# A change to a kernel

A Trainium2 kernel in raw Bass for eight cores. Each change is traced through the code before it is run; then its result is given, and at the end why.

## The inputs

From the reference program:

~~~python
D_MODEL = 1024
BATCH = 2
SEQ = 8192
DEPTH = 1
CHUNK = 64
MIX_WIDTH = D_MODEL
A_WIDTH = MIX_WIDTH // 2
B_WIDTH = MIX_WIDTH - A_WIDTH
GMLP_BLOCK = 128
A_HEADS = 4
A_HEAD_DIM = A_WIDTH // A_HEADS
CONV_WIDTH = 31
FFN_HIDDEN = ((8 * D_MODEL + 3 * 256 - 1) // (3 * 256)) * 256
IN_WIDTH = 2 * A_WIDTH + 2 * B_WIDTH
RMS_EPS = 1e-6
LN_EPS = 1e-5
def setup_inputs(seed: int = 0) -> dict:
    key = jax.random.key(seed)
    ks = jax.random.split(key, 20)
    f32 = jnp.float32
    d = D_MODEL
    inp = {}
    inp['x'] = jax.random.normal(ks[0], (BATCH, SEQ, d), f32)
    inp['norm1_g'] = 1.0 + 0.05 * jax.random.normal(ks[1], (d,), f32)
    inp['w_in'] = jax.random.normal(ks[2], (d, IN_WIDTH), f32) * d ** -0.5
    inp['gmlp_ln_g'] = 1.0 + 0.05 * jax.random.normal(ks[3], (A_WIDTH,), f32)
    inp['gmlp_ln_b'] = 0.02 * jax.random.normal(ks[4], (A_WIDTH,), f32)
    inp['gmlp_w_s'] = jax.random.normal(ks[5], (A_HEADS, GMLP_BLOCK, GMLP_BLOCK), f32) * GMLP_BLOCK ** -0.5
    inp['gmlp_b_s'] = 1.0 + 0.1 * jax.random.normal(ks[6], (A_HEADS, GMLP_BLOCK), f32)
    inp['conv_w'] = jax.random.normal(ks[7], (CONV_WIDTH, B_WIDTH), f32) * CONV_WIDTH ** -0.5
    inp['conv_b'] = 0.02 * jax.random.normal(ks[8], (B_WIDTH,), f32)
    inp['conv_ln_g'] = 1.0 + 0.05 * jax.random.normal(ks[9], (B_WIDTH,), f32)
    inp['conv_ln_b'] = 0.02 * jax.random.normal(ks[10], (B_WIDTH,), f32)
    inp['w_out'] = jax.random.normal(ks[11], (MIX_WIDTH, d), f32) * MIX_WIDTH ** -0.5
    inp['norm2_g'] = 1.0 + 0.05 * jax.random.normal(ks[12], (d,), f32)
    inp['w_gate'] = jax.random.normal(ks[13], (d, FFN_HIDDEN), f32) * d ** -0.5
    inp['w_up'] = jax.random.normal(ks[14], (d, FFN_HIDDEN), f32) * d ** -0.5
    inp['w_down'] = jax.random.normal(ks[15], (FFN_HIDDEN, d), f32) * FFN_HIDDEN ** -0.5
    inp['final_norm_g'] = 1.0 + 0.05 * jax.random.normal(ks[16], (d,), f32)
    return inp
~~~

## The kernel

This version passes the check below. Parts that the changes do not touch are left out, as marked.

~~~python
import numpy as np
from contextlib import ExitStack
import concourse.bass as bass
import concourse.mybir as mybir
from concourse.bass_utils import run_bass_kernel_spmd
F32 = mybir.dt.float32
BF16 = mybir.dt.bfloat16
AF = mybir.ActivationFunctionType
ALU = mybir.AluOpType
NCORES = 8
D = 1024
TOK = 2048
NT = TOK // 128
NG = 4
FH = 2816
PORTIONS = [5, 5, 4, 4, 4]
NP = len(PORTIONS)
OFFS = [sum(PORTIONS[:p]) for p in range(NP + 1)]
NPC = max(PORTIONS)
HEAD = 2
UNITS = [(p, g) for p in range(NP - 2) for g in range(NG)] + [(p, g) for p in (NP - 2, NP - 1) for g in range(NG - 1)]
UNITS += [(NP - 2, NG - 1), (NP - 1, NG - 1)]
NU = len(UNITS)
CHUNKS = [sum(PORTIONS[p] for p, _ in UNITS[:ui]) for ui in range(NU + 1)]
FINAL = 4 * (NU - 5)
LAST = [(NU - 2, c) for c in range(PORTIONS[NP - 2])] + [(NU - 1, c) for c in range(PORTIONS[NP - 1])]
HALO = 32
CW = 31
QUADS = 8
HSC = 540
RMS_EPS = 1e-6
LN_EPS = 1e-5
C_LG, C_LB, C_CB, C_GT, C_LNB, C_CWQ, C_ID, C_ID32 = 0, 4, 8, 12, 16, 20, 148, 276
C_END = 308
SEMS = (
    "d_cpk", "d_g1", "d_xh", "d_x0", "d_x1", "d_x2", "d_x3", "d_wb0", "d_wb1", "d_wb2", "d_wb3", "d_wv0", "d_wv1", "d_wu", "d_wst", "d_bs", "d_wout",
    "d_g2", "d_g3", "d_wa_0", "d_wa_1", "d_wb_0", "d_wb_1", "d_wm", "d_wd_0", "d_wd_1", "d_hsth", "d_hst0", "d_hst1", "d_hst2", "d_hst3", "d_hs0", "d_hs1",
    "d_T0", "d_T1", "d_y0", "d_y1", "d_y2", "d_y3", "d_yh",
    "a_warm", "a_bs", "a_sq1", "a_T", "a_gv", "a_gu", "a_th", "a_thh", "a_cT", "a_cn", "a_si", "a_sq2", "a_sl", "a_sq3", "a_lh", "a_std",
    "v_small", "v_grow", "v_cw", "v_wst", "v_ones", "v_bias", "v_xs", "v_glu", "v_gluh", "v_vst", "v_vn", "v_tmp", "v_ya", "v_cst",
    "v_res", "v_act", "v_acc", "v_lh", "v_eps", "v_r3", "v_out",
    "p_T", "p_g", "p_bs", "p_rs", "p_zh", "p_zb", "p_zv", "p_sp", "p_zu", "p_cv", "p_E1", "p_E2", "p_F", "p_gu", "p_dn", "p_lh",
    "g_half", "g_eps", "g_r1", "g_rv", "g_rc", "g_nc", "g_r2", "g_r3",
)
def build_program():
    nc = bass.Bass("TRN2", target_bir_lowering=False)
    def din(name, shape, dt=F32):
        return nc.dram_tensor(name, list(shape), dt, kind="ExternalInput").ap()
    x_d = din("x", [TOK, D])
    xh_d = din("xh", [HALO, D])
    win_d = din("w_in", [128, 4 * 4096])
    wout_d = din("w_out", [8, 128, D])
    wg_d = din("w_gate", [128, FH * 8])
    wu_d = din("w_up", [128, FH * 8])
    wd_d = din("w_down", [128, FH // 128 * D])
    rows_d = din("rows", [128, 3 * D])
    bsb_d = din("bsb", [128, 512])
    cpk_d = din("cpk", [128, C_END])
    wst_d = din("wst", [128, 512])
    y_d = nc.dram_tensor("y", [TOK, D], F32, kind="ExternalOutput").ap()
    h_d = nc.dram_tensor("h_scratch", [512, HALO + TOK], BF16, kind="Internal").ap()
# ... lines 62 to 66 left out
    ARENA_BYTES = 212000
    with ExitStack() as stack:
        arena = stack.enter_context(nc.sbuf_tensor("arena", [128, ARENA_BYTES // 2], BF16))
        psall = stack.enter_context(nc.psum_tensor("psall", [128, 4096], F32))
        s = {n: stack.enter_context(nc.semaphore(n)) for n in SEMS}
        top = [0]
        def place(off, shape, dt):
            n = int(np.prod(shape[1:]))
            ap = arena[:, off // 2:(off + n * (4 if dt == F32 else 2)) // 2]
            if dt == F32:
                ap = ap.bitcast(F32)
            if len(shape) == 3:
                ap = ap.rearrange("p (a b) -> p a b", a=shape[1])
            return ap
        def region(nbytes):
            off = top[0]
            top[0] = off + (nbytes + 63) // 64 * 64
            assert top[0] <= ARENA_BYTES, top[0]
            return off
        def sb(shape, dt):
            return place(region(int(np.prod(shape[1:])) * (4 if dt == F32 else 2)), shape, dt)
        def bank(i, n=512):
            return psall[:, i * 512:i * 512 + n]
        def bank16(i):
            return bank(i).bitcast(BF16)
        xres = sb([128, NT, D], F32)
        o_slot = [region(8192) for _ in range(2)]
        xsT = [place(o, [128, 8, 512], BF16) for o in o_slot]
        cT = [place(o, [128, 4, 512], F32) for o in o_slot]
        o_win = region(32768)
        win_f = place(o_win, [128, 4 * 4096], BF16)
        win_b = win_f[:, 0:8192].rearrange("p (k c n) -> p k c n", k=4, c=8)
        win_v = win_f[:, 8192:12288].rearrange("p (c n) -> p c n", c=8)
        win_u = win_f[:, 12288:16384].rearrange("p (c n) -> p c n", c=8)
        o_wout = region(16384)
        wout_f = place(o_wout, [128, 8 * D], BF16)
        wout = wout_f.rearrange("p (c n) -> p c n", c=8)
        hs = sb([128, 16, HSC], BF16)
        o_cw = region(8192)
        cw = place(o_cw, [128, 16 * QUADS, 32], BF16)
        cpk = sb([128, C_END], F32)
        identb = sb([128, 128], BF16)
# ... lines 109 to 112 left out
        o_xs = region(4096)
        xs = [place(o_xs + 2048 * i, [128, D], BF16) for i in range(2)]
        o_v = region(8192)
        vb = [place(o_v + 2048 * i, [128, 512], F32) for i in range(2)]
        vn = [place(o_v + 4096 + 1024 * j, [128, 512], BF16) for j in range(4)]
        o_u = region(10240)
        uT = [place(o_u + 2048 * i, [128, 512], F32) for i in range(2)]
        tmp = place(o_u + 4096, [128, 512], F32)
        hst = [place(o_u + 6144 + 1024 * i, [128, 512], BF16) for i in range(2)]
        sig = [sb([128, 512], F32) for _ in range(2)]
        junk = sb([128, D], BF16)
        o_out = region(16384)
        yaT = [place(o_out + 4096 * i, [128, 4, 512], BF16) for i in range(2)]
        cn = [place(o_out + 8192 + 1024 * j, [128, 512], BF16) for j in range(4)]
        yTb = place(o_out + 12288, [128, 4, 512], BF16)
        xh = place(o_v, [128, D], F32)
        xsTh = place(o_out + 12288, [128, 8, HALO], BF16)
        wstf = tmp.rearrange("p (h i) -> p h i", h=4)
        bsb = uT[0].rearrange("p (h i) -> p h i", h=4)
        ones = uT[1][:, 0:128]
        g1row = place(o_out, [128, D], F32)
        bsrow = place(o_out + 4096, [128, 512], F32)
        sigh = place(o_out + 8192, [128, 128], F32)
        hsth = place(o_out + 8704, [128, 128], BF16)
        hst2 = cn[2:4]
        hnT = [xsT[0], place(o_v, [128, 8, 512], BF16), xsT[1], place(o_cw, [128, 8, 512], BF16)]
        o_ffn = [o_win, o_wout]
        wgb = [place(o, [128, NPC * 1024], BF16) for o in o_ffn]
        wub = [place(o + NPC * 2048, [128, NPC * 1024], BF16) for o in o_ffn]
        wdb = [place(o + NPC * 4096, [128, NPC * D], BF16) for o in o_ffn]
        actT = [place(o_u + 5120 * i, [128, NPC, 512], BF16) for i in range(2)]
        sl = sig
        g3row = place(o_xs, [128, D], F32)
        ot = [place(o_out + 4096 * i, [128, D], F32) for i in range(4)]
        identf = cpk[:, C_ID:C_ID + 128]
        ss1, ss2, ss3 = stats[:, 0:17], stats[:, 17:33], stats[:, 33:49]
        r1, r2, r3 = stats[:, 49:66], stats[:, 66:82], stats[:, 82:98]
        mvv, mvc = stats[:, 98:130], stats[:, 130:162]
        rv, rc = stats[:, 162:178], stats[:, 178:194]
        bnv = [stats[:, 194 + 6 * i:200 + 6 * i] for i in range(2)]
        bnc = [stats[:, 206 + 6 * i:212 + 6 * i] for i in range(2)]
        eps = [stats[:, 218 + i:219 + i] for i in range(2)]
        nc_ = stats[:, 224:240]
        half = stats[:, 220:221]
        ss3h = stats[:, 221:222]
        ss3e = stats[:, 222:223]
        std = stats[:, 223:224]
        HALO_N = 4
        def tile_of(t):
            return t if t < 4 else t + 1
        def dma_T(n):
            return s[f"d_T{n % 2}"], 16 * ((n - HALO_N - 1) // 2 + 1)
        def glu_of(g, k):
            return 4 * g + k
        def staging(m):
            if m in (2, 3):
                return hst2[m - 2], s[f"d_hst{m}"], 16
            return hst[m % 2], s[f"d_hst{m % 2}"], 16 * ((m - 4) // 2 + 2 if m >= 4 else 1)
        def load_count(p):
            return p // 2 + 1
        ZB_BANKS = [(2, 3), (4, 5), (2, 3), (4, 5)]
        ZV_BANKS = [2, 3, 4, 5]
        E1_BANKS = [6, 7, 0, 1]
        E2_BANKS = [6, 6, 7, 7]
        SP_BANKS = [0, 1, 0, 1]
        ZU_BANKS = [2, 3, 2, 3]
        F_BANKS = [4, 6, 4, 6]
        F3_BANKS = [0, 6, 0, 6]
        PG_BANKS, PU_BANKS = [2, 3], [4, 5]
        PD_BANKS = [6, 0]
        def sync_program(sp):
            def load_x_first(t):
                sp.dma_start(out=xres[:, t, :], in_=x_v[:, t, :]).then_inc(s[f"d_x{t}"], 16)
# ... lines 186 to 193 left out
            sp.dma_start(out=wstf[:], in_=wst_d.rearrange("p (h i) -> p h i", h=4)).then_inc(s["d_wst"], 16)
            def load_x(t):
                sp.dma_start(out=xres[:, t, :], in_=x_v[:, t, :]).then_inc(s[f"d_x{t % 4}"], 16)
            def store_h(g, k):
                m = glu_of(g, k)
                lo = HALO + 512 * g
                sp.wait_ge(s["v_glu"], m + 1)
                buf, done, _ = staging(m)
                sp.dma_start(out=h_d[128 * k:128 * k + 128, lo:lo + 512], in_=buf).then_inc(done, 16)
            def load_hs(g, hf):
                for k in (2 * hf, 2 * hf + 1):
                    _, done, value = staging(glu_of(g, k))
                    sp.wait_ge(done, value)
                if g == 0:
                    sp.wait_ge(s["d_hsth"], 16)
                else:
                    sp.wait_ge(s["p_cv"], 4 * (g - 1) + 2 * hf + 2)
                for sh in range(4):
                    lo = 512 * g + HALO - 28 - sh
                    sp.dma_start(out=hs[32 * sh:32 * sh + 32, 8 * hf:8 * hf + 8, :],
                                 in_=h_v[:, 8 * hf:8 * hf + 8, lo:lo + HSC]).then_inc(s[f"d_hs{hf}"], 16)
            def transpose_tile(n):
                sp.wait_ge(s["v_xs"], n + 1)
                if n <= NT:
                    g, j = (n - 1) // 4, (n - 1) % 4
                    out = xsT[g % 2]
                    if g >= 2:
                        sp.wait_ge(s["p_E1"], 4 * (g - 1))
                else:
                    g, j = (n - 1 - NT) // 4, (n - 1) % 4
                    out = hnT[g]
                    if g != 1:
                        sp.wait_ge(s["p_E1"], {0: 12, 2: 16, 3: 16}[g])
                    else:
                        sp.wait_ge(s["p_sp"], 16)
                sp.dma_start_transpose(out=out[:, :, 128 * j:128 * j + 128], in_=xs[n % 2]).then_inc(s[f"d_T{n % 2}"], 16)
            sp.wait_ge(s["d_wb1"], 16)
            sp.wait_ge(s["a_sq1"], 4)
            for k in range(4):
                load_x(4 + k)
            store_h(0, 0)
            store_h(0, 1)
            sp.wait_ge(s["v_gluh"], 1)
            sp.dma_start(out=h_d[:, 0:HALO].rearrange("(k c) t -> c k t", c=128),
                         in_=hsth.rearrange("p (k t) -> p k t", k=4)).then_inc(s["d_hsth"], 16)
            store_h(0, 2)
            transpose_tile(tile_of(4))
            store_h(0, 3)
            transpose_tile(tile_of(5))
            transpose_tile(tile_of(6))
            transpose_tile(tile_of(7))
            load_hs(0, 0)
            load_hs(0, 1)
            for g in range(1, NG):
                if g == NG - 1:
                    sp.wait_ge(s["v_xs"], NT + 1)
                    sp.dma_start(out=grow[:], in_=rows_d[:, D:2 * D]).then_inc(s["d_g2"], 16)
                store_h(g, 0)
                if g == NG - 1:
                    transpose_tile(1 + NT)
                store_h(g, 1)
                if g < NG - 1:
                    for k in range(4):
                        sp.wait_ge(s["a_sq1"], tile_of(4 * g + k) + 1)
                        load_x(4 * g + 4 + k)
                load_hs(g, 0)
                store_h(g, 2)
                if g == NG - 1:
                    transpose_tile(1 + NT + 1)
                store_h(g, 3)
                if g == NG - 1:
                    transpose_tile(1 + NT + 2)
                transpose_tile(1 + NT + 3 if g == NG - 1 else tile_of(4 * g + 4))
                load_hs(g, 1)
                if g < NG - 1:
                    for j in range(1, 4):
                        transpose_tile(tile_of(4 * g + 4 + j))
            for t in range(4, NT):
                transpose_tile(1 + NT + t)
            for n in range(2 * NT - 1, 2 * NT + 1):
                sp.wait_ge(*dma_T(n))
            sp.dma_start(out=g3row[:], in_=rows_d[:, 2 * D:3 * D]).then_inc(s["d_g3"], 16)
            for t in range(NT - 1):
                sp.wait_ge(s["v_out"], t + 1)
                sp.dma_start(out=y_v[:, t, :], in_=ot[t % 4][:]).then_inc(s[f"d_y{t % 4}"], 16)
            sp.wait_ge(s["v_out"], NT)
            sp.dma_start(out=y_v[:, NT - 1, 0:512], in_=ot[3][:, 0:512]).then_inc(s["d_y3"], 16)
            for i in range(4):
                sp.wait_ge(s[f"d_y{i}"], 16 * (NT // 4))
            sp.wait_ge(s["d_yh"], 16)
        def pool_program(gp):
            n_eps = [0]
            def rsqrt(out, var, e, done, npart=128):
                i = n_eps[0] % 2
                gp.tensor_scalar(out=eps[i][0:npart, :], in0=var, scalar1=e, scalar2=1.0, op0=ALU.add,
                                 op1=ALU.mult).then_inc(s["g_eps"], 1)
                n_eps[0] += 1
                gp.wait_ge(s["g_eps"], n_eps[0])
                gp.tensor_tensor(out=out, in0=eps[i][0:npart, :], in1=half[0:npart, :], op=ALU.pow).then_inc(s[done], 1)
            def x_rsqrt(n):
                npart = HALO if n == HALO_N else 128
                gp.wait_ge(s["a_sq1"], n + 1)
                rsqrt(r1[0:npart, n:n + 1], ss1[0:npart, n:n + 1], RMS_EPS, "g_r1", npart)
            def v_rsqrt(t):
                gp.wait_ge(s["v_vst"], t + 1)
                rsqrt(rv[:, t:t + 1], mvv[:, 2 * t + 1:2 * t + 2], LN_EPS, "g_rv")
            def c_rsqrt(t):
                gp.wait_ge(s["v_cst"], t + 1)
                rsqrt(rc[:, t:t + 1], mvc[:, 2 * t + 1:2 * t + 2], LN_EPS, "g_rc")
                gp.wait_ge(s["g_rc"], t + 1)
                gp.tensor_scalar(out=nc_[:, t:t + 1], in0=mvc[:, 2 * t:2 * t + 1], scalar1=rc[:, t:t + 1], scalar2=-1.0,
                                 op0=ALU.mult, op1=ALU.mult).then_inc(s["g_nc"], 1)
            def h_rsqrt(t):
                gp.wait_ge(s["a_sq2"], t + 1)
                rsqrt(r2[:, t:t + 1], ss2[:, t:t + 1], RMS_EPS, "g_r2")
            def y_rsqrt(t):
                gp.wait_ge(s["a_sq3"], t + 1)
                rsqrt(r3[:, t:t + 1], ss3[:, t:t + 1], RMS_EPS, "g_r3")
            def load_gate_up(p):
# ... lines 313 to 318 left out
                for lo, hi, done in parts:
                    if p == 0 and lo == HEAD:
                        gp.wait_ge(s["d_hs1"], 64 * NG)
                    lo, hi = 1024 * lo, 1024 * hi
                    gp.dma_start(out=wgb[b][:, lo:hi], in_=wg_d[:, f0 + lo:f0 + hi]).then_inc(s[done], 16)
                    gp.dma_start(out=wub[b][:, lo:hi], in_=wu_d[:, f0 + lo:f0 + hi]).then_inc(s[done], 16)
            def load_down(p):
                b, n, f0 = p % 2, PORTIONS[p], OFFS[p] * 1024
                if p >= 2:
                    gp.wait_ge(s["p_dn"], 4 * NG * (p - 1))
                gp.dma_start(out=wdb[b][:, 0:1024 * n], in_=wd_d[:, f0:f0 + 1024 * n]).then_inc(s[f"d_wd_{b}"], 16)
            def load_win(lo, hi, done):
                gp.dma_start(out=win_f[:, lo:hi], in_=win_d[:, lo:hi]).then_inc(s[done], 16)
# ... lines 332 to 346 left out
            for i in range(NG):
# ... lines 348 to 356 left out
                if i + 1 < NG:
                    for j in range(4):
                        x_rsqrt(1 + 4 * (i + 1) + j)
                else:
                    gp.wait_ge(s["p_zu"], 4 * NG)
                    load_gate_up(0)
# ... lines 363 to 378 left out
        def tensor_program(pe):
            held = {}
            def wait_bank(*banks):
                for b in banks:
                    if b in held:
                        pe.wait_ge(*held[b])
            def transposes(n, b, npart=128):
                wait_bank(b)
                pe.wait_ge(s["v_xs"], n + 1)
                for dc in range(8):
                    ins = pe.transpose(out=bank16(b)[:, dc * 128:dc * 128 + npart],
                                       in_=xs[n % 2][0:npart, dc * 128:(dc + 1) * 128],
                                       identity=identb[0:npart, 0:npart])
                ins.then_inc(s["p_T"], 1)
                held[b] = (s["a_T"], n + 1)
            def z_b(g, k):
                m = glu_of(g, k)
                pe.wait_ge(s[f"d_wb{k}"], 16)
                bg, ba = ZB_BANKS[k]
                for b, c0 in ((bg, 128), (ba, 0)):
                    wait_bank(b)
                    for dc in range(8):
                        ins = pe.matmul(bank(b), lhsT=win_b[:, k, dc, c0:c0 + 128], rhs=xsT[g % 2][:, dc, :],
                                        start=(dc == 0), stop=(dc == 7))
                    ins.then_inc(s["p_zb"], 1)
                    held[b] = (s["v_glu"], m + 1)
            def z_halo():
                wait_bank(6, 7)
                pe.wait_ge(s["a_T"], HALO_N + 1)
                for k in range(4):
                    pe.wait_ge(s[f"d_wb{k}"], 16)
                    for b, c0 in ((6, 128), (7, 0)):
                        for dc in range(8):
                            ins = pe.matmul(bank(b)[:, HALO * k:HALO * k + HALO], lhsT=win_b[:, k, dc, c0:c0 + 128],
                                            rhs=xsTh[:, dc, :], start=(dc == 0), stop=(dc == 7))
                ins.then_inc(s["p_zh"], 1)
                held[6] = held[7] = (s["v_gluh"], 1)
            def z_v(g, j):
                t, b = 4 * g + j, ZV_BANKS[j]
                wait_bank(b)
                pe.wait_ge(*dma_T(tile_of(t)))
                for dc in range(8):
                    ins = pe.matmul(bank(b), lhsT=xsT[g % 2][:, dc, 128 * j:128 * j + 128], rhs=win_v[:, dc, :],
                                    start=(dc == 0), stop=(dc == 7))
                ins.then_inc(s["p_zv"], 1)
                held[b] = (s["a_gv"], t + 1)
            def spatial(g, h):
                b = SP_BANKS[h]
                wait_bank(b)
                pe.wait_ge(s["v_wst"], 2)
                for j in range(4):
                    pe.wait_ge(s["v_vn"], 4 * g + j + 1)
                    ins = pe.matmul(bank(b)[:, 128 * j:128 * j + 128], lhsT=vn[j][:, 128 * h:128 * h + 128],
                                    rhs=wsT[:, h, :], start=True, stop=True)
                ins.then_inc(s["p_sp"], 1)
                held[b] = (s["v_tmp"], 4 * g + h + 1)
            def z_u(g, h):
                b = ZU_BANKS[h]
                wait_bank(b)
                pe.wait_ge(s["d_wu"], 16)
                for dc in range(8):
                    ins = pe.matmul(bank(b), lhsT=win_u[:, dc, 128 * h:128 * h + 128], rhs=xsT[g % 2][:, dc, :],
                                    start=(dc == 0), stop=(dc == 7))
                ins.then_inc(s["p_zu"], 1)
                held[b] = (s["a_gu"], 4 * g + h + 1)
            def conv(g, k):
                b = k % 2
                wait_bank(b)
                pe.wait_ge(s["v_cw"], 1)
                pe.wait_ge(s[f"d_hs{k // 2}"], 64 * (g + 1))
                for q in range(QUADS):
                    for j in range(4):
                        ins = pe.matmul(bank(b)[32 * j:32 * j + 32, :], lhsT=cw[:, (4 * k + j) * QUADS + q, :],
                                        rhs=hs[:, 4 * k + j, 28 - 4 * q:28 - 4 * q + 512],
                                        start=(q == 0), stop=(q == QUADS - 1), tile_position=(0, 32 * j))
                ins.then_inc(s["p_cv"], 1)
                held[b] = (s["a_cT"], 4 * g + k + 1)
# ... lines 456 to 468 left out
            def stage_E2(g):
                wait_bank(*E2_BANKS)
                for j in range(4):
                    pe.wait_ge(s["a_cn"], 4 * g + j + 1)
                    for k in range(4):
                        b, lo = E2_BANKS[k], 512 * (k % 2)
                        ins = pe.transpose(out=bank16(b)[:, lo + 128 * j:lo + 128 * j + 128],
                                           in_=cn[j][:, 128 * k:128 * k + 128], identity=identb[:])
                        if j == 3:
                            ins.then_inc(s["p_E2"], 1)
                            held[b] = (s["a_si"], 4 * g + k + 1)
# ... lines 480 to 493 left out
            def gate_up(ui, c):
# ... lines 495 to 498 left out
                else:
                    pe.wait_ge(s[f"d_wa_{b}" if c < HEAD else f"d_wb_{b}"], 32 * load_count(p))
                if c == 0:
                    for j in range(4):
# ... lines 503 to 510 left out
            def down(ui, j):
                p, g = UNITS[ui]
                n, bk = PORTIONS[p], PD_BANKS[j % 2]
                wait_bank(bk, bk + 1)
                pe.wait_ge(s[f"d_wd_{p % 2}"], 16 * load_count(p))
                pe.wait_ge(s["v_act"], CHUNKS[ui + 1])
                for hf in range(2):
                    for c in range(n):
                        ins = pe.matmul(bank(bk + hf), lhsT=actT[ui % 2][:, c, 128 * j:128 * j + 128],
                                        rhs=wdb[p % 2][:, 1024 * c + 512 * hf:1024 * c + 512 * hf + 512], start=(c == 0), stop=(c == n - 1))
                ins.then_inc(s["p_dn"], 1)
                held[bk] = held[bk + 1] = (s["v_acc"], 4 * ui + j + 1)
# ... lines 523 to 544 left out
            def keep_warm(n):
                for _ in range(n):
                    pe.matmul(bank(7), lhsT=identb, rhs=identb.unsqueeze(1).broadcast_to([128, 4, 128]), start=True, stop=True)
            pe.wait_ge(s["v_small"], 1)
            def z_v_half(j, hf):
                b = ZV_BANKS[j]
                pe.wait_ge(s[f"d_wv{hf}"], 16)
                if hf == 0:
                    wait_bank(b)
                    pe.wait_ge(s["a_T"], j + 1)
                for dc in range(4 * hf, 4 * hf + 4):
                    ins = pe.matmul(bank(b), lhsT=xsT[0][:, dc, 128 * j:128 * j + 128], rhs=win_v[:, dc, :],
                                    start=(dc == 0), stop=(dc == 7))
                if hf == 1:
                    ins.then_inc(s["p_zv"], 1)
                    held[b] = (s["a_gv"], j + 1)
# ... lines 561 to 580 left out
            for i in range(NG):
                g = i - 1
                if i == 0:
                    for k in range(4):
# ... lines 585 to 591 left out
                        z_b(0, k)
                else:
                    for j in range(4):
                        z_v(i, j)
# ... lines 596 to 625 left out
            for ui in range(2, NU):
                for c in range(PORTIONS[UNITS[ui][0]]):
                    gate_up(ui, c)
                    if c < 4 and ui < NU - 1:
                        down(ui - 1, c)
            for j in range(4):
                down_last(j)
        def scalar_program(act):
            last_square = []
            def square(src, npart, out, done, count):
                if last_square:
                    act.wait_ge(*last_square[-1])
                act.activation(out=junk[0:npart, 0:src.shape[1]], in_=src, func=AF.Square, scale=1.0 / 32.0,
                               accum_out=out).then_inc(s[done], 1)
                last_square.append((s[done], count))
            def x_square(t):
                act.wait_ge(s[f"d_x{t % 4}"], 16 * (t // 4 + 1))
                n = tile_of(t)
                square(xres[:, t, :], 128, ss1[:, n:n + 1], "a_sq1", n + 1)
            def h_square(t):
                act.wait_ge(s["v_res"], t + 1)
                square(xres[:, t, :], 128, ss2[:, t:t + 1], "a_sq2", t + 1)
            def y_square(t):
                if t < NT - 1:
                    act.wait_ge(s["v_acc"], FINAL + t + 1)
                    square(xres[:, t, :], 128, ss3[:, t:t + 1], "a_sq3", t + 1)
                else:
                    act.wait_ge(s["v_lh"], 1)
                    square(xres[:, t, 0:512], 128, ss3[:, t:t + 1], "a_sq3", t + 1)
                    act.wait_ge(s["v_acc"], FINAL + t + 1)
                    square(xres[:, t, 512:1024], 128, ss3h, "a_lh", 1)
            def evacuate(n, b, npart=128):
                act.wait_ge(s["p_T"], n + 1)
                if n == HALO_N:
                    out = xsTh[:]
                else:
                    out = xsT[0][:, :, 128 * n:128 * n + 128]
                act.copy(out=out, in_=bank16(b).rearrange("p (c t) -> p c t", c=8)[:, :, 0:npart]).then_inc(s["a_T"], 1)
            def gelu_v(t):
                act.wait_ge(s["p_zv"], t + 1)
                if t >= 2:
                    act.wait_ge(s["v_vn"], t - 1)
                else:
                    act.wait_ge(s["v_xs"], HALO_N + 1)
                act.activation(out=vb[t % 2], in_=bank(ZV_BANKS[t % 4]), func=AF.Gelu_apprx_tanh).then_inc(s["a_gv"], 1)
            def gelu_u(g, h):
                act.wait_ge(s["p_zu"], 4 * g + h + 1)
                if 4 * g + h >= 2:
                    act.wait_ge(s["v_ya"], 4 * g + h - 1)
                else:
                    act.wait_ge(s["v_bias"], 1)
                act.activation(out=uT[h % 2], in_=bank(ZU_BANKS[h]), func=AF.Gelu_apprx_tanh).then_inc(s["a_gu"], 1)
            def tanh(m, b):
                act.wait_ge(s["p_zb"], 2 * m + 1)
                if m >= 2:
                    act.wait_ge(s["v_glu"], m - 1)
                act.activation(out=sig[m % 2], in_=bank(b), func=AF.Tanh, scale=0.5).then_inc(s["a_th"], 1)
            def evacuate_conv(g, k):
                act.wait_ge(s["p_cv"], 4 * g + k + 1)
                act.activation(out=cT[g % 2][:, k, :], in_=bank(k % 2), func=AF.Identity,
                               bias=cpk[:, C_CB + k:C_CB + k + 1], scale=1.0).then_inc(s["a_cT"], 1)
            def c_normal(t):
                g, j = t // 4, t % 4
                act.wait_ge(s["g_nc"], t + 1)
                if g >= 1:
                    act.wait_ge(s["p_E2"], 4 * g)
                elif j >= 2:
                    act.wait_ge(s[f"d_hst{j}"], 16)
                else:
                    act.wait_ge(s["d_hsth"], 16)
                act.activation(out=cn[j], in_=bank(E1_BANKS[j]), func=AF.Identity, scale=rc[:, t:t + 1],
                               bias=nc_[:, t:t + 1]).then_inc(s["a_cn"], 1)
            def silu_conv(g, k):
                lo = 512 * (k % 2)
                act.wait_ge(s["p_E2"], 4 * g + 2 * (k // 2) + 2)
                if g >= 1:
                    act.wait_ge(s["p_F"], 4 * g)
                act.activation(out=yTb[:, k, :], in_=bank16(E2_BANKS[k])[:, lo:lo + 512], func=AF.Silu,
                               scale=cpk[:, C_LG + k:C_LG + k + 1], bias=cpk[:, C_LB + k:C_LB + k + 1]).then_inc(s["a_si"], 1)
            def silu(ui, c):
                m = CHUNKS[ui] + c
                act.wait_ge(s["p_gu"], 2 * m + 1)
                if m >= 2:
                    act.wait_ge(s["v_act"], m - 1)
                act.activation(out=sl[m % 2], in_=bank(PG_BANKS[m % 2]), func=AF.Silu).then_inc(s["a_sl"], 1)
            act.wait_ge(s["v_ones"], 1)
            act.activation(out=junk[:, 0:128], in_=ones, func=AF.Square, scale=1.0 / 32.0).then_inc(s["a_warm"], 1)
            last_square.append((s["a_warm"], 1))
            x_square(0)
            x_square(1)
            evacuate(0, 0)
            x_square(2)
            evacuate(1, 1)
            act.wait_ge(s["p_bs"], 1)
            act.copy(out=bsb, in_=bank(6).rearrange("p (h i) -> p h i", h=4)).then_inc(s["a_bs"], 1)
            x_square(3)
            evacuate(2, 0)
            act.wait_ge(s["d_xh"], 16)
            square(xh[0:HALO, :], HALO, ss1[0:HALO, HALO_N:HALO_N + 1], "a_sq1", HALO_N + 1)
            evacuate(3, 1)
            evacuate(HALO_N, 0, HALO)
            act.wait_ge(s["d_cpk"], 16)
            for i in range(NG):
                g = i - 1
                for j in range(4):
                    gelu_v(4 * i + j)
                if i == 0:
                    for k in range(4):
                        if k == 3:
                            act.wait_ge(s["p_zh"], 1)
                            act.activation(out=sigh, in_=bank(6, 128), func=AF.Tanh, scale=0.5).then_inc(s["a_thh"], 1)
                        tanh(glu_of(0, k), ZB_BANKS[k][0])
                    x_square(4)
                    x_square(5)
                else:
                    tanh(glu_of(i, 0), ZB_BANKS[0][0])
                    for k in range(4):
                        evacuate_conv(g, k)
                    c_normal(4 * g)
                    tanh(glu_of(i, 1), ZB_BANKS[1][0])
                    c_normal(4 * g + 1)
                    c_normal(4 * g + 2)
                    c_normal(4 * g + 3)
                    tanh(glu_of(i, 2), ZB_BANKS[2][0])
                    for k in range(4):
                        silu_conv(g, k)
                    tanh(glu_of(i, 3), ZB_BANKS[3][0])
                for h in range(4):
                    gelu_u(i, h)
                    if i == 0 and h == 0:
                        x_square(6)
                        x_square(7)
                    if 1 <= i < NG - 1:
                        x_square(4 * (i + 1) + h)
                if i >= 1:
                    for j in range(4):
                        h_square(4 * g + j)
            g = NG - 1
            silu(0, 0)
            silu(0, 1)
            for k in range(4):
                evacuate_conv(g, k)
            silu(0, 2)
            for j in range(4):
                c_normal(4 * g + j)
            silu(0, 3)
            silu(0, 4)
            for k in range(4):
                silu_conv(g, k)
            silu(1, 0)
            for j in range(4):
                h_square(4 * g + j)
            for c in range(1, PORTIONS[0]):
                silu(1, c)
            for ui in range(2, NU):
                for c in range(PORTIONS[UNITS[ui][0]]):
                    silu(ui, c)
                    if c < 4 and NU - 5 <= ui - 1 < NU - 2:
                        y_square(4 * (ui - 1 - NU + 5) + c)
            for j in range(4):
                if j == 2:
                    act.wait_ge(s["a_sq3"], 1)
                    act.activation(out=std, in_=ss3[:, 0:1], func=AF.Sqrt, scale=1.0).then_inc(s["a_std"], 1)
                y_square(NT - 4 + j)
            act.wait_ge(s["a_lh"], 1)
            act.wait_ge(s["v_eps"], 1)
            act.wait_ge(s["a_std"], 1)
            act.activation(out=std, in_=ss3h, func=AF.Sqrt, scale=1.0, bias=ss3e).then_inc(s["a_std"], 1)
            act.wait_ge(s["v_out"], NT + 1)
            act.dma_start(out=y_v[:, NT - 1, 512:1024], in_=ot[3][:, 512:1024]).then_inc(s["d_yh"], 16)
        def vector_program(dve):
            small = [0]
            def step(ins):
                small[0] += 1
                ins.then_inc(s["v_small"], 1)
            def after_small():
                dve.wait_ge(s["v_small"], small[0])
            def scale_xs(n, src, rr, npart=128, row=grow):
                if n - 2 > HALO_N:
                    dve.wait_ge(*dma_T(n - 2))
                elif n >= 2:
                    dve.wait_ge(s["p_T"], n - 1)
                dve.scalar_tensor_tensor(out=xs[n % 2][0:npart, :], in0=src, scalar=rr, in1=row[0:npart, :], op0=ALU.mult,
                                         op1=ALU.mult).then_inc(s["v_xs"], 1)
            def xs_tile(t):
                n = tile_of(t)
                dve.wait_ge(s["g_r1"], n + 1)
                scale_xs(n, xres[:, t, :], r1[:, n:n + 1], row=bank(4, 1024) if t == 0 else grow)
            def hn_tile(t):
                dve.wait_ge(s["g_r2"], t + 1)
                dve.wait_ge(s["d_g2"], 16)
                scale_xs(1 + NT + t, xres[:, t, :], r2[:, t:t + 1])
            def glu(m, b):
                dve.wait_ge(s["a_th"], m + 1)
                dve.wait_ge(s["p_zb"], 2 * m + 2)
                if m >= 4:
                    _, done, value = staging(m)
                    dve.wait_ge(done, value - 16)
                dve.scalar_tensor_tensor(out=staging(m)[0], in0=sig[m % 2], scalar=1.0, in1=bank(b), op0=ALU.add,
                                         op1=ALU.mult).then_inc(s["v_glu"], 1)
            def v_stats(t):
                dve.wait_ge(s["a_gv"], t + 1)
                step(dve.bn_stats(out=bnv[t % 2], in_=vb[t % 2]))
                after_small()
                dve.bn_aggr(out=mvv[:, 2 * t:2 * t + 2], in_=bnv[t % 2]).then_inc(s["v_vst"], 1)
            def v_normal(t):
                g, j = t // 4, t % 4
                dve.wait_ge(s["g_rv"], t + 1)
                if g >= 1:
                    dve.wait_ge(s["p_sp"], 4 * g)
                dve.tensor_scalar(out=vn[j], in0=vb[t % 2], scalar1=mvv[:, 2 * t:2 * t + 1], scalar2=rv[:, t:t + 1],
                                  op0=ALU.subtract, op1=ALU.mult).then_inc(s["v_vn"], 1)
            def gate_u(g, h):
                n = 4 * g + h
                if n >= 1:
                    dve.wait_ge(s["v_ya"], n)
                else:
                    dve.wait_ge(s["v_bias"], 1)
                dve.wait_ge(s["p_sp"], n + 1)
                dve.scalar_tensor_tensor(
                    out=tmp.rearrange("p (j i) -> p j i", j=4), in0=bank(SP_BANKS[h]).rearrange("p (j i) -> p j i", j=4),
                    scalar=cpk[:, C_GT + h:C_GT + h + 1], in1=biasT[:, h:h + 1, :].broadcast_to([128, 4, 128]),
                    op0=ALU.mult, op1=ALU.add).then_inc(s["v_tmp"], 1)
                dve.wait_ge(s["v_tmp"], n + 1)
                dve.wait_ge(s["a_gu"], n + 1)
                if g >= 2:
                    dve.wait_ge(s["p_F"], 4 * (g - 1))
                dve.tensor_tensor(out=yaT[g % 2][:, h, :], in0=tmp, in1=uT[h % 2], op=ALU.mult).then_inc(s["v_ya"], 1)
            def c_stats(t):
                b = E1_BANKS[t % 4]
                dve.wait_ge(s["p_E1"], t + 1)
                step(dve.bn_stats(out=bnc[t % 2], in_=bank(b)))
                after_small()
                dve.bn_aggr(out=mvc[:, 2 * t:2 * t + 2], in_=bnc[t % 2]).then_inc(s["v_cst"], 1)
            def residual(t):
                b = (F3_BANKS if t >= NT - 4 else F_BANKS)[t % 4]
                dve.wait_ge(s["p_F"], t + 1)
                dve.tensor_tensor(out=xres[:, t, :], in0=xres[:, t, :], in1=bank(b, 1024), op=ALU.add).then_inc(s["v_res"], 1)
            def multiply(ui, c):
                m = CHUNKS[ui] + c
                dve.wait_ge(s["a_sl"], m + 1)
                dve.wait_ge(s["p_gu"], 2 * m + 2)
                if ui >= 2:
                    dve.wait_ge(s["p_dn"], 4 * (ui - 1))
                dve.tensor_tensor(out=actT[ui % 2][:, c, :], in0=sl[m % 2], in1=bank(PU_BANKS[m % 2]),
                                  op=ALU.mult).then_inc(s["v_act"], 1)
            def accumulate(ui, j):
                t = 4 * UNITS[ui][1] + j
                dve.wait_ge(s["p_dn"], 4 * ui + j + 1)
                dve.tensor_tensor(out=xres[:, t, :], in0=xres[:, t, :], in1=bank(PD_BANKS[j % 2], 1024),
                                  op=ALU.add).then_inc(s["v_acc"], 1)
            def accumulate_last(j):
                t, bk = NT - 4 + j, PD_BANKS[j % 2]
                if j == 3:
# ... lines 880 to 883 left out
                    dve.tensor_tensor(out=xres[:, t, 512:1024], in0=xres[:, t, 512:1024], in1=bank(bk + 1),
                                      op=ALU.add).then_inc(s["v_acc"], 1)
                else:
                    dve.wait_ge(s["p_dn"], 4 * (NU - 2) + j + 1)
                    dve.tensor_tensor(out=xres[:, t, :], in0=xres[:, t, :], in1=bank(bk, 1024), op=ALU.add).then_inc(
                        s["v_acc"], 1)
            def output_last():
                t = NT - 1
                dve.wait_ge(s["a_sq3"], NT)
                dve.tensor_scalar(out=ss3e, in0=ss3[:, t:t + 1], scalar1=RMS_EPS, scalar2=1.0, op0=ALU.add,
                                  op1=ALU.mult).then_inc(s["v_eps"], 1)
                output(NT - 2)
                dve.wait_ge(s["a_std"], 2)
# ... lines 897 to 899 left out
                dve.wait_ge(s["v_acc"], FINAL + NT)
                dve.wait_ge(s["d_y3"], 16 * (t // 4))
                for lo in (0, 512):
                    dve.scalar_tensor_tensor(out=ot[3][:, lo:lo + 512], in0=xres[:, t, lo:lo + 512], scalar=r3[:, t:t + 1],
                                             in1=g3row[:, lo:lo + 512], op0=ALU.mult, op1=ALU.mult).then_inc(s["v_out"], 1)
            def output(t):
                dve.wait_ge(s["g_r3"], t + 1)
                if t == 0:
                    dve.wait_ge(s["d_g3"], 16)
                if t >= 4:
                    dve.wait_ge(s[f"d_y{t % 4}"], 16 * (t // 4))
                dve.scalar_tensor_tensor(out=ot[t % 4], in0=xres[:, t, :], scalar=r3[:, t:t + 1], in1=g3row[:],
                                         op0=ALU.mult, op1=ALU.mult).then_inc(s["v_out"], 1)
            dve.memset(ones, 1.0).then_inc(s["v_ones"], 1)
            dve.wait_ge(s["d_cpk"], 16)
            step(dve.tensor_copy(out=identb[:], in_=identf))
            dve.wait_ge(s["p_g"], 1)
            xs_tile(0)
            dve.tensor_copy(out=grow[:], in_=bank(4, 1024)).then_inc(s["v_grow"], 1)
            dve.wait_ge(s["v_grow"], 1)
            xs_tile(1)
            xs_tile(2)
            xs_tile(3)
            dve.wait_ge(s["g_r1"], HALO_N + 1)
            scale_xs(HALO_N, xh[0:HALO, :], r1[0:HALO, HALO_N:HALO_N + 1], HALO)
            for i in range(NG):
                g = i - 1
# ... lines 927 to 934 left out
                if i == 0:
                    glu(glu_of(0, 0), ZB_BANKS[0][1])
                    id_b = cpk[:, C_ID32:C_ID32 + 32].unsqueeze(1).broadcast_to([128, 16 * QUADS, 32])
                    cw_b = cpk[:, C_CWQ:C_CWQ + 16 * QUADS].unsqueeze(2).broadcast_to([128, 16 * QUADS, 32])
                    dve.scalar_tensor_tensor(out=cw[:], in0=cw_b, scalar=0.5, in1=id_b, op0=ALU.mult, op1=ALU.mult).then_inc(
                        s["v_cw"], 1)
                    glu(glu_of(0, 1), ZB_BANKS[1][1])
                    dve.wait_ge(s["d_wst"], 16)
                    dve.memset(wstf[64:128, :, 0:64], 0.0).then_inc(s["v_wst"], 1)
                    dve.wait_ge(s["v_wst"], 1)
                    dve.tensor_copy(out=wsT[:], in_=wstf).then_inc(s["v_wst"], 1)
                    glu(glu_of(0, 2), ZB_BANKS[2][1])
                    dve.wait_ge(s["a_thh"], 1)
                    dve.wait_ge(s["p_zh"], 1)
                    dve.scalar_tensor_tensor(out=hsth, in0=sigh, scalar=1.0, in1=bank(7, 128), op0=ALU.add,
                                             op1=ALU.mult).then_inc(s["v_gluh"], 1)
                    dve.wait_ge(s["v_wst"], 2)
                    dve.wait_ge(s["p_rs"], 1)
                    dve.wait_ge(s["a_bs"], 1)
                    for h in range(4):
                        ins = dve.scalar_tensor_tensor(out=biasT[:, h, :], in0=bank(7)[:, 128 * h:128 * h + 128],
                                                       scalar=cpk[:, C_LNB + h:C_LNB + h + 1], in1=bsb[:, h, :],
                                                       op0=ALU.mult, op1=ALU.add)
                    ins.then_inc(s["v_bias"], 1)
                    glu(glu_of(0, 3), ZB_BANKS[3][1])
                    xs_tile(4)
                else:
                    if i + 1 == NG:
                        hn_tile(0)
                    glu(glu_of(i, 0), ZB_BANKS[0][1])
                    for j in range(4):
                        c_stats(4 * g + j)
                    for k in range(1, 4):
                        glu(glu_of(i, k), ZB_BANKS[k][1])
                        if i + 1 == NG and k >= 2:
                            hn_tile(k - 1)
                for h in range(4):
                    gate_u(i, h)
                    if i == 0 and h == 0:
                        xs_tile(5)
                    elif i == 0 and h == 1:
                        xs_tile(6)
                        xs_tile(7)
                    elif h % 2 == 1 and 1 <= i < NG - 1:
                        xs_tile(4 * (i + 1) + h // 2)
                    elif h == 1 and i == NG - 1:
                        hn_tile(3)
                if i >= 1:
                    for j in range(4):
                        residual(4 * g + j)
                        if j >= 2 and i + 1 < NG:
                            xs_tile(4 * (i + 1) + j)
                        elif j < 2 and i + 1 == NG:
                            hn_tile(4 + j)
            g = NG - 1
            multiply(0, 0)
            hn_tile(6)
            multiply(0, 1)
            hn_tile(7)
            multiply(0, 2)
            for j in range(4):
                c_stats(4 * g + j)
            multiply(0, 3)
            hn_tile(8)
# ... lines 999 to 1011 left out
            for ui in range(2, NU):
                for c in range(PORTIONS[UNITS[ui][0]]):
                    multiply(ui, c)
                    if c < 4 and ui < NU - 1:
                        accumulate(ui - 1, c)
                        t = 4 * (ui - 1 - NU + 5) + c
                        if t >= 1:
                            output(t - 1)
                    if ui == NU - 1 and c == 0:
                        output(NT - 5)
            for j in range(4):
                accumulate_last(j)
                if j == 3:
                    output_last()
                elif j >= 1:
                    output(NT - 5 + j)
        with nc.Block() as block:
# ... lines 1029 to 1032 left out
            block.sync(sync_program)
    return nc
_NC_CACHE = {}
def _get_nc():
    if "nc" not in _NC_CACHE:
        _NC_CACHE["nc"] = build_program()
    return _NC_CACHE["nc"]
def kernel(x, norm1_g, w_in, gmlp_ln_g, gmlp_ln_b, gmlp_w_s, gmlp_b_s, conv_w, conv_b,
           conv_ln_g, conv_ln_b, w_out, norm2_g, w_gate, w_up, w_down, final_norm_g):
    f = lambda a: np.ascontiguousarray(np.asarray(a, dtype=np.float32))
    x = f(x)
    B, SEQ, _ = x.shape
    xf = x.reshape(B * SEQ, D)
    cores_per_batch = NCORES // B
    def row(v):
        return np.broadcast_to(f(v).reshape(1, -1), (128, f(v).size))
    def cols(v):
        return f(v).reshape(4, 128).T
    rows = np.ascontiguousarray(np.concatenate([row(norm1_g), row(norm2_g), row(final_norm_g)], axis=1))
    taps = np.zeros((32, 512), np.float32)
    taps[0:CW] = f(conv_w)[::-1]
# ... lines 1054 to 1062 left out
    cpk[:, C_ID32:C_ID32 + 32] = np.tile(np.eye(32, dtype=np.float32), (4, 1))
    wst = np.ascontiguousarray(f(gmlp_w_s).transpose(2, 0, 1).reshape(128, 512))
    bsb = np.ascontiguousarray(row(gmlp_b_s))
    def by_rows(w, width):
        w = f(w).reshape(-1, 128, w.shape[1] // width, width)
        return np.ascontiguousarray(w.transpose(1, 2, 0, 3)).reshape(128, -1)
    wi = f(w_in)
    glu = [wi[:, c:c + 128] for k in range(4) for c in (1024 + 128 * k, 1536 + 128 * k)]
# ... lines 1071 to 1076 left out
    for c in range(NCORES):
        r0 = c * TOK
        if c % cores_per_batch == 0:
            xh = np.zeros((HALO, D), np.float32)
        else:
            xh = np.ascontiguousarray(xf[r0 - HALO:r0])
        m = dict(shared)
# ... lines 1084 to 1088 left out
    out = np.concatenate([np.asarray(r["y"], dtype=np.float32) for r in res.results], axis=0)
    return out.reshape(B, SEQ, D)
~~~

## The check

Each version is built for the chip and then run in the instruction-level simulator with its race detector on. The run must end, and the outputs must be finite and agree with the reference within bounds. A version can fail by a data race, a semaphore race, a deadlock, NaN or inf, wrong values, a read of memory that it has not written, or a refusal by the build. The simulator fills memory that was never written with NaN and refuses most reads of bytes that still belong to an earlier tile. The race detector takes semaphore waits and drains, with what follows from them, as order. Queue order serves between TensorE's matmuls and transposes, except in the row-tile case below; on another engine it does not order a compute instruction's write after an earlier compute instruction's read, whatever the distance. It also counts as data races, when nothing orders them, two engines on one PSUM bank and 32-partition quadrant, reads included; two matmuls from different row tiles of one tiling mode into one bank and quadrant; and two Pool instructions in which different Q7 cores both read or both write the same 16 partitions, the cores being counted from each operand's start partition. A wait on an engine's compute instruction covers its earlier compute instructions. Most reads of SBUF or PSUM bytes last written under another tensor's name are refused, padding included.

## Change 1, to the kernel above

~~~diff
--- before.py
+++ after.py
@@ -132,6 +132,7 @@
         ones = uT[1][:, 0:128]
         g1row = place(o_out, [128, D], F32)
         bsrow = place(o_out + 4096, [128, 512], F32)
+        xs67 = [place(o_out + 4096 + 2048 * i, [128, D], BF16) for i in range(2)]
         sigh = place(o_out + 8192, [128, 128], F32)
         hsth = place(o_out + 8704, [128, 128], BF16)
         hst2 = cn[2:4]
@@ -160,6 +161,8 @@
         HALO_N = 4
         def tile_of(t):
             return t if t < 4 else t + 1
+        def scaled(n):
+            return xs67[n - tile_of(6)] if n in (tile_of(6), tile_of(7)) else xs[n % 2]
         def dma_T(n):
             return s[f"d_T{n % 2}"], 16 * ((n - HALO_N - 1) // 2 + 1)
         def glu_of(g, k):
@@ -226,7 +229,7 @@
                         sp.wait_ge(s["p_E1"], {0: 12, 2: 16, 3: 16}[g])
                     else:
                         sp.wait_ge(s["p_sp"], 16)
-                sp.dma_start_transpose(out=out[:, :, 128 * j:128 * j + 128], in_=xs[n % 2]).then_inc(s[f"d_T{n % 2}"], 16)
+                sp.dma_start_transpose(out=out[:, :, 128 * j:128 * j + 128], in_=scaled(n)).then_inc(s[f"d_T{n % 2}"], 16)
             sp.wait_ge(s["d_wb1"], 16)
             sp.wait_ge(s["a_sq1"], 4)
             for k in range(4):
@@ -241,9 +244,12 @@
             store_h(0, 3)
             transpose_tile(tile_of(5))
             transpose_tile(tile_of(6))
+            load_hs(0, 0)
             transpose_tile(tile_of(7))
-            load_hs(0, 0)
             load_hs(0, 1)
+            for k in range(4):
+                sp.wait_ge(s["a_sq1"], tile_of(4 + k) + 1)
+                load_x(8 + k)
             for g in range(1, NG):
                 if g == NG - 1:
                     sp.wait_ge(s["v_xs"], NT + 1)
@@ -252,7 +258,7 @@
                 if g == NG - 1:
                     transpose_tile(1 + NT)
                 store_h(g, 1)
-                if g < NG - 1:
+                if g == 2:
                     for k in range(4):
                         sp.wait_ge(s["a_sq1"], tile_of(4 * g + k) + 1)
                         load_x(4 * g + 4 + k)
@@ -735,8 +741,9 @@
                             act.wait_ge(s["p_zh"], 1)
                             act.activation(out=sigh, in_=bank(6, 128), func=AF.Tanh, scale=0.5).then_inc(s["a_thh"], 1)
                         tanh(glu_of(0, k), ZB_BANKS[k][0])
-                    x_square(4)
-                    x_square(5)
+                        if k >= 2:
+                            x_square(2 * k)
+                            x_square(2 * k + 1)
                 else:
                     tanh(glu_of(i, 0), ZB_BANKS[0][0])
                     for k in range(4):
@@ -752,9 +759,6 @@
                     tanh(glu_of(i, 3), ZB_BANKS[3][0])
                 for h in range(4):
                     gelu_u(i, h)
-                    if i == 0 and h == 0:
-                        x_square(6)
-                        x_square(7)
                     if 1 <= i < NG - 1:
                         x_square(4 * (i + 1) + h)
                 if i >= 1:
@@ -801,11 +805,11 @@
             def after_small():
                 dve.wait_ge(s["v_small"], small[0])
             def scale_xs(n, src, rr, npart=128, row=grow):
-                if n - 2 > HALO_N:
+                if n - 2 > HALO_N + 2:
                     dve.wait_ge(*dma_T(n - 2))
-                elif n >= 2:
+                elif 2 <= n <= HALO_N + 2:
                     dve.wait_ge(s["p_T"], n - 1)
-                dve.scalar_tensor_tensor(out=xs[n % 2][0:npart, :], in0=src, scalar=rr, in1=row[0:npart, :], op0=ALU.mult,
+                dve.scalar_tensor_tensor(out=scaled(n)[0:npart, :], in0=src, scalar=rr, in1=row[0:npart, :], op0=ALU.mult,
                                          op1=ALU.mult).then_inc(s["v_xs"], 1)
             def xs_tile(t):
                 n = tile_of(t)
@@ -956,8 +960,9 @@
                                                        scalar=cpk[:, C_LNB + h:C_LNB + h + 1], in1=bsb[:, h, :],
                                                        op0=ALU.mult, op1=ALU.add)
                     ins.then_inc(s["v_bias"], 1)
+                    xs_tile(4)
                     glu(glu_of(0, 3), ZB_BANKS[3][1])
-                    xs_tile(4)
+                    xs_tile(5)
                 else:
                     if i + 1 == NG:
                         hn_tile(0)
@@ -970,11 +975,8 @@
                             hn_tile(k - 1)
                 for h in range(4):
                     gate_u(i, h)
-                    if i == 0 and h == 0:
-                        xs_tile(5)
-                    elif i == 0 and h == 1:
-                        xs_tile(6)
-                        xs_tile(7)
+                    if i == 0 and h < 2:
+                        xs_tile(6 + h)
                     elif h % 2 == 1 and 1 <= i < NG - 1:
                         xs_tile(4 * (i + 1) + h // 2)
                     elif h == 1 and i == NG - 1:
~~~

### Trace

1. The diff in order.
 - `xs67`: two [128, 1024] bf16 views at `o_out + 4096` and `o_out + 6144`, over `bsrow` and `yaT[1]`.
 - `scaled(n)`: n = 7 and 8 (tiles 6, 7) go to `xs67[0]`, `xs67[1]`; every other n to `xs[n % 2]`.
 - `transpose_tile`: source is `scaled(n)`; semaphores `d_T0`, `d_T1` kept.
 - Sync: `load_hs(0, 0)` moves ahead of the transpose of n = 8; loads of x tiles 8..11 move before the loop; inside it only g = 2 loads.
 - Scalar: `x_square(4..7)` move into the `tanh` loop at k = 2 and 3.
 - `scale_xs`: the `dma_T(n - 2)` wait starts at n = 9; the `p_T` wait covers n = 2..6; n = 7 and 8 have neither.
 - Vector: `xs_tile(4)` goes before `glu(0, 3)`, `xs_tile(5)` after it, tiles 6 and 7 after `gate_u(0, 0)` and `gate_u(0, 1)`.

2. Bytes of `xs67`. [128, 1024] bf16 is 2048 B a partition, so it covers `o_out + 4096` to `o_out + 8192`. `sigh` starts at 8192 and `g1row` ends at 4096. `bsrow` covers 4096 to 6144. Can the write of n = 7 overtake a reader of `bsrow`? The vector program passes `dve.wait_ge(s["a_bs"], 1)` before `v_bias`, hence before `xs_tile(6)`. `a_bs` follows the scalar wait on `p_bs`, and `bank(6)` with that semaphore is the product of the bias row. The exact matmul is left out, but `bsrow` has no other evident reader and the chain is in place. No growth in space, since the view is inside an existing region.

3. Can `yaT[1]` overwrite `xs67` while a transpose reads it? `yaT[1]` is first written in `gate_u(1, 0)`, behind `p_sp >= 5`. `spatial(1, 0)` waits `v_vn` up to 8, which needs `a_gv` 8 and so `p_zv` 8. `z_v(1, 2)` and `z_v(1, 3)` wait `dma_T(7)` and `dma_T(8)`: d_T1 >= 16*((7-5)//2+1) = 32, and d_T0 >= 16*((8-5)//2+1) = 32. Only n = 5 and 7 can have raised d_T1 by then, as n = 9 is scaled only after d_T1 >= 32. So 32 means both landed, and the reuse closes.

4. The `xs` slots. n = 5 uses `xs[1]` behind p_T >= 4 (n = 3 transposed on TensorE). n = 6 uses `xs[0]` behind p_T >= 5 (n = 4). n = 9 reuses `xs[1]`, last read by the transpose of n = 5; its wait is d_T1 >= 32, the full sum of n = 5 and 7. n = 10 waits d_T0 >= 32, the full sum of n = 6 and 8. No overwrite hazard.

5. The x loads. `load_x(8 + k)` raises d_x{k} from 32 to 48. It follows `a_sq1 >= tile_of(4 + k) + 1`, and `x_square(4 + k)` waited d_x{k} >= 32, so no two loads share a semaphore in flight. In the loop g = 2 loads 12..15 behind a_sq1 of tiles 8..11. Each tile 4..15 is loaded once.

6. Progress. `x_square(4)` needs d_x0 32, issued on sync before `store_h(0, 0)`. `tanh(0, 2)` needs v_glu 1, and `tanh(0, 3)` needs v_glu 2; the vector engine gives both before `xs_tile(4)`. `xs_tile(4)` needs g_r1 6, from a_sq1 6, which comes at k = 2, before `tanh(0, 3)`. The pool calls ahead of `x_rsqrt` are left out in part; the printed ones show no cycle. Sync's wait for a_sq1 9 comes from `x_square(7)` at k = 3. `load_hs(0, 0)` needs d_hst0, d_hst1 and d_hsth, all issued above it. No cycle among the printed lines.

7. The removed wait had a second effect: did it also keep two transposes of one semaphore apart? Before the change, scaling n = 7 required `dma_T(5)` = d_T1 >= 16, and sync issues the transpose of n = 7 only after v_xs >= 8. So n = 7 could not be issued until n = 5 was complete. Now `scale_xs(7)` tests 5 > 6, false, and 2 <= 7 <= 6, false: no d_T wait. `scale_xs(8)` likewise.

8. Does something else order n = 7 after completion of n = 5? On sync between them stand `store_h(0, 3)` (wait v_glu 4), the transpose of n = 6 (wait v_xs 7) and the wait v_xs 8; for g = 1 `transpose_tile` waits on no `p_E1` and no d_T. On the vector engine, v_xs 8 follows g_r1 8, `gate_u(0, 0)` (p_sp 1, a_gu 1), and p_T waits. p_sp 1 comes from `spatial(0, 0)` on v_vn 4, and a_gu 1 from `z_u(0, 0)` on `xsT[0]`; tiles 0..3 were made by TensorE transposes, not by DMA. g_r1 8 follows from a_sq1 8, which is d_x. Nothing reaches d_T1. The same holds for n = 6 and n = 8 on d_T0: `load_hs(0, 0)`, now between them, waits only on d_hst0, d_hst1 and d_hsth.

9. Who waits at the intermediate value? `z_v(1, 0)` does `pe.wait_ge(*dma_T(5))`, d_T1 >= 16, and then reads `xsT[1][:, dc, 0:128]`, written by the transpose of n = 5. `z_v(1, 1)` waits d_T0 >= 16 for n = 6. With n = 5 and n = 7 in flight together, each adds up to 16 in pieces: 8 of one and 8 of the other satisfy the wait, as does n = 7 alone. Both being on the sync queue does not help: the Trainium skill's DMA page says completion is not FIFO per issuing engine, and that two in-flight DMAs sharing one semaphore let a wait for the first pass early. PE has no earlier printed wait covering n = 7's completion. Lines 585 to 591 and 596 to 625 are left out, but `z_v(1, 0)` opens the printed i = 1 body, and its own bound is 16.

10. Ranking. The riskiest memory overlay, `xs67` over `yaT[1]`, closes through `z_v(1, 2..3)`. The d_T waits at 16 do not close: increments of n = 5 and n = 7 (and of 6 and 8) are unordered and either can meet them. The unordered read of `xsT[1]` is a consequence of that same ambiguous wait, so the semaphore race should be what is reported, whatever the timing in the simulator. The forecast is C, with a data race as the less likely label.

Verdict before the run: it fails with a semaphore race (chance of passing: 7 in 100).

### Result

The version failed with a semaphore race.

~~~text
SemaphoreRace: PE (I-404) waits for semaphore $134 d_T1 >= 16, which can be met by SP (I-7137) (incremented it to 16) and also by SP (I-7143) (incremented it to 32): on hardware the wait may pass after either.
~~~

## Trying a fix

Steps 7 to 9 found it: PE's `d_T1 >= 16` is `z_v(1, 0)`; SP's I-7137 is the transpose of n = 5 and I-7143 that of n = 7. Sync must wait for `dma_T(n - 2)` before n = 7, and likewise n = 8.

~~~diff
--- before.py
+++ after.py
@@ -230,4 +230,6 @@
                     else:
                         sp.wait_ge(s["p_sp"], 16)
+                if n in (tile_of(6), tile_of(7)):
+                    sp.wait_ge(*dma_T(n - 2))
                 sp.dma_start_transpose(out=out[:, :, 128 * j:128 * j + 128], in_=scaled(n)).then_inc(s[f"d_T{n % 2}"], 16)
             sp.wait_ge(s["d_wb1"], 16)
~~~

The increments of n = 7 and 8 now follow the full 16 of n = 5 and 6, so neither can help meet PE's earlier waits. The awaited transposes are already issued, so no cycle arises, and the vector engine keeps its freedom. From n = 9 the wait in `scale_xs` keeps the pairs apart. The remaining risk is a second fault in the left-out Pool or TensorE lines, above all an unseen reader of `bsrow`; the printed chains make that unlikely. Chance of passing: 90 in 100.

The patched version passed the check.

The pass confirms that the waits on sync remove the ambiguity without a deadlock; the patched version was not run on a chip. The patch cures the fault. It gives up having n = 5 and 7, or n = 6 and 8, in flight together, and holds what sync issues behind them; `scale_xs` stays free. Waits in `scale_xs` would also order them, but take back part of the change. No run tested the n = 8 wait alone.

## Why change 1 failed

The rule that the message applies: an increment that a wait does not count can help to meet it when it is ordered neither after the wait nor after the increments that the wait counts. The Trainium skill's DMA page agrees, so a chip could be harmed too: `xsT[1]` may be read before it lands (not run). In the passing kernel `scale_xs(7)` and `scale_xs(8)` waited for `dma_T(5)` and `dma_T(6)`, and sync issued each transpose only after its `v_xs`. That put the increments of n = 7 and 8 after those that PE's waits count, which is safe; an order after the waits themselves would have served as well.

The trace in hindsight. Steps 7 to 9 decided it: the lost `dma_T` wait, the search for a substitute order, and the consumer that waits for the smaller count.

Step 2 rests on the left-out bias matmul, and step 6 on partly left-out pool calls. The patched version leaves the `xs67` placement, the moved loads and the moved squares as they were, and the check found no race or deadlock there. Step 9's second pair, n = 6 and 8, is not named by the message; the patched version orders it as well.

To carry over. When a change gives DMA sources more buffers and drops the wait that guarded slot reuse, check whether that wait also kept two DMAs on one semaphore from being in flight together, and whether any consumer waits for the smaller count. If so, the later DMA's increment must be ordered after that wait or after the increments that the wait counts, or the later DMA must be given a semaphore of its own.
